# Rebalancing the expert up-products between routing and expert phases: 64 early tiles on odd indices, even/odd interleaved expert loop, deeper buffers

A Trainium2 kernel in raw Bass, reviewed for correctness before it was run.

## The reference

~~~python
import jax
import jax.numpy as jnp
from jax import lax
import numpy as np
D_MODEL = 1024
BATCH = 1
SEQ = 512
DEPTH = 1
ATT_HEADS = 8
ATT_KV_HEADS = 2
ATT_HEAD_DIM = 64
ATT_GROUP = ATT_HEADS // ATT_KV_HEADS
ATT_WIDTH = ATT_HEADS * ATT_HEAD_DIM
ATT_KV_WIDTH = ATT_KV_HEADS * ATT_HEAD_DIM
WINDOW = 128
ATT_BLOCK = 128
DN_HEADS = 4
DN_HEAD_DIM = 128
DN_WIDTH = DN_HEADS * DN_HEAD_DIM
CONV_WIDTH = 4
DN_CHUNK = 64
D_MIX = ATT_WIDTH + DN_WIDTH
IN_SPLITS = (ATT_WIDTH, ATT_KV_WIDTH, ATT_KV_WIDTH, 3 * DN_WIDTH, DN_HEADS, DN_HEADS, DN_WIDTH)
D_IN_PROJ = ATT_WIDTH + 2 * ATT_KV_WIDTH + 4 * DN_WIDTH + 2 * DN_HEADS
PEER_HEADS = 8
N_KEYS = 128
N_EXPERTS = N_KEYS * N_KEYS
PEER_QDIM = 128
PEER_HALF = PEER_QDIM // 2
PEER_TOPK = 16
PEER_TOKEN_BLOCK = 128
EPS = 1e-6
kernel_name = "hybrid_swa_sink_gdn_peer_block"
def rms_norm(x, g):
    xf = x.astype(jnp.float32)
    y = xf * lax.rsqrt(jnp.mean(xf * xf, axis=-1, keepdims=True) + EPS)
    return (y * g.astype(jnp.float32)).astype(x.dtype)
def l2norm(x):
    return x * lax.rsqrt(jnp.sum(x * x, axis=-1, keepdims=True) + EPS)
def sliding_window_sink_attention(q, k, v, sinks):
    B, S = q.shape[0], q.shape[1]
    nb = S // ATT_BLOCK
    f32 = jnp.float32
    qb = q.reshape(B, nb, ATT_BLOCK, ATT_KV_HEADS, ATT_GROUP, ATT_HEAD_DIM).astype(f32)
    def band(t):
        tb = t.reshape(B, nb, ATT_BLOCK, ATT_KV_HEADS, ATT_HEAD_DIM).astype(f32)
        prev = jnp.pad(tb[:, :-1], ((0, 0), (1, 0), (0, 0), (0, 0), (0, 0)))
        return jnp.concatenate([prev, tb], axis=2)
    kb, vb = band(k), band(v)
    s = jnp.einsum('bnqhgd,bnkhd->bnhgqk', qb, kb) * (ATT_HEAD_DIM ** -0.5)
    qi = jnp.arange(ATT_BLOCK)[:, None]
    kj = jnp.arange(2 * ATT_BLOCK)[None, :]
    rel = qi + ATT_BLOCK - kj
    in_window = (rel >= 0) & (rel < WINDOW)
    key_exists = (jnp.arange(nb)[:, None, None] > 0) | (kj[None] >= ATT_BLOCK)
    mask = in_window[None] & key_exists
    s = jnp.where(mask[None, :, None, None], s, -jnp.inf)
    sink = sinks.astype(f32).reshape(ATT_KV_HEADS, ATT_GROUP)[None, None, :, :, None, None]
    m = jnp.maximum(jnp.max(s, axis=-1, keepdims=True), sink)
    p = jnp.exp(s - m)
    denom = jnp.sum(p, axis=-1, keepdims=True) + jnp.exp(sink - m)
    o = jnp.einsum('bnhgqk,bnkhd->bnqhgd', p / denom, vb)
    return o.reshape(B, S, ATT_WIDTH)
def causal_conv_silu(x, w):
    S = x.shape[1]
    xp = jnp.pad(x, ((0, 0), (CONV_WIDTH - 1, 0), (0, 0)))
    y = sum(xp[:, j:j + S] * w[j] for j in range(CONV_WIDTH))
    return jax.nn.silu(y)
def gated_delta_rule(q, k, v, g, beta):
    B, S, H, D = q.shape
    C = DN_CHUNK
    nc = S // C
    f32 = jnp.float32
    def chunks(t):
        return t.reshape(B, nc, C, H, D).transpose(0, 3, 1, 2, 4)
    q, k, v = chunks(q), chunks(k), chunks(v)
    g = g.reshape(B, nc, C, H).transpose(0, 3, 1, 2)
    beta = beta.reshape(B, nc, C, H).transpose(0, 3, 1, 2)
    gc = jnp.cumsum(g, axis=-1)
    causal = jnp.tril(jnp.ones((C, C), dtype=bool))
    strict = jnp.tril(jnp.ones((C, C), dtype=bool), k=-1)
    diff = gc[..., :, None] - gc[..., None, :]
    decay_mat = jnp.where(causal, jnp.exp(jnp.where(causal, diff, 0.0)), 0.0)
    kb = k * beta[..., None]
    m_low = jnp.where(strict, jnp.einsum('bhncd,bhnjd->bhncj', kb, k) * decay_mat, 0.0)
    a_mat = m_low + jnp.eye(C, dtype=f32)
    rhs = jnp.concatenate([v * beta[..., None], kb * jnp.exp(gc)[..., None]], axis=-1)
    sol = lax.linalg.triangular_solve(a_mat, rhs, left_side=True, lower=True, unit_diagonal=True)
    u, w = sol[..., :D], sol[..., D:]
    qk = jnp.where(causal, jnp.einsum('bhncd,bhnjd->bhncj', q, k) * decay_mat, 0.0)
    q_dec = q * jnp.exp(gc)[..., None]
    k_dec = k * jnp.exp(gc[..., -1:] - gc)[..., None]
    chunk_decay = jnp.exp(gc[..., -1])
    def step(state, inp):
        u_c, w_c, qk_c, qd_c, kd_c, cd_c = inp
        v_new = u_c - jnp.einsum('bhcd,bhde->bhce', w_c, state)
        o_c = jnp.einsum('bhcd,bhde->bhce', qd_c, state) + jnp.einsum('bhcj,bhje->bhce', qk_c, v_new)
        state = state * cd_c[..., None, None] + jnp.einsum('bhcd,bhce->bhde', kd_c, v_new)
        return state, o_c
    xs = tuple(jnp.moveaxis(t, 2, 0) for t in (u, w, qk, q_dec, k_dec, chunk_decay))
    init = jnp.zeros((B, H, D, D), dtype=f32)
    _, o = lax.scan(step, init, xs)
    return o.transpose(1, 0, 3, 2, 4).reshape(B, S, H, D)
def peer(xn, w_q, sub_keys, u_tab, v_tab):
    B, S, D = xn.shape
    T = B * S
    xt = xn.reshape(T, D)
    q = (xt @ w_q).reshape(T, PEER_HEADS, 2, PEER_HALF)
    s = jnp.einsum('thpc,hpnc->thpn', q, sub_keys)
    s_top, i_top = lax.top_k(s, PEER_TOPK)
    cand_s = (s_top[:, :, 0, :, None] + s_top[:, :, 1, None, :]).reshape(T, PEER_HEADS, PEER_TOPK * PEER_TOPK)
    cand_i = (i_top[:, :, 0, :, None] * N_KEYS + i_top[:, :, 1, None, :]).reshape(T, PEER_HEADS, PEER_TOPK * PEER_TOPK)
    best_s, pos = lax.top_k(cand_s, PEER_TOPK)
    idx = jnp.take_along_axis(cand_i, pos, axis=-1)
    gate = jax.nn.softmax(best_s.astype(jnp.float32), axis=-1).astype(xn.dtype)
    nblk = T // PEER_TOKEN_BLOCK
    hk = PEER_HEADS * PEER_TOPK
    def block(args):
        xb, ib, gb = args
        act = jax.nn.gelu(jnp.einsum('tkd,td->tk', u_tab[ib], xb), approximate=False)
        return jnp.einsum('tk,tkd->td', act * gb, v_tab[ib])
    out = lax.map(block, (xt.reshape(nblk, PEER_TOKEN_BLOCK, D),
                          idx.reshape(nblk, PEER_TOKEN_BLOCK, hk),
                          gate.reshape(nblk, PEER_TOKEN_BLOCK, hk)))
    return out.reshape(B, S, D)
def hybrid_layer(h, norm_mix_g, w_in, att_q_norm_g, att_k_norm_g, att_sinks, att_out_norm_g,
                 dn_conv_w, dn_a_log, dn_dt_bias, dn_out_norm_g, w_out, norm_ffn_g,
                 peer_w_q, peer_sub_keys, peer_u, peer_v):
    B, S, _ = h.shape
    f32 = jnp.float32
    xn = rms_norm(h, norm_mix_g)
    proj = xn @ w_in
    offs = []
    acc = 0
    for width in IN_SPLITS[:-1]:
        acc += width
        offs.append(acc)
    q_a, k_a, v_a, qkv_d, a_d, b_d, z_d = jnp.split(proj, offs, axis=-1)
    q_a = rms_norm(q_a.reshape(B, S, ATT_HEADS, ATT_HEAD_DIM), att_q_norm_g)
    k_a = rms_norm(k_a.reshape(B, S, ATT_KV_HEADS, ATT_HEAD_DIM), att_k_norm_g)
    v_a = v_a.reshape(B, S, ATT_KV_HEADS, ATT_HEAD_DIM)
    att = sliding_window_sink_attention(q_a, k_a, v_a, att_sinks).astype(h.dtype)
    att = rms_norm(att, att_out_norm_g)
    qkv = causal_conv_silu(qkv_d.astype(f32), dn_conv_w.astype(f32))
    q_d, k_d, v_d = jnp.split(qkv, 3, axis=-1)
    shp = (B, S, DN_HEADS, DN_HEAD_DIM)
    q_d = l2norm(q_d.reshape(shp)) * (DN_HEAD_DIM ** -0.5)
    k_d = l2norm(k_d.reshape(shp))
    v_d = v_d.reshape(shp)
    g = -jnp.exp(dn_a_log.astype(f32)) * jax.nn.softplus(a_d.astype(f32) + dn_dt_bias.astype(f32))
    beta = jax.nn.sigmoid(b_d.astype(f32))
    o = gated_delta_rule(q_d, k_d, v_d, g, beta)
    o = rms_norm(o, dn_out_norm_g) * jax.nn.silu(z_d.astype(f32).reshape(shp))
    dn = o.reshape(B, S, DN_WIDTH).astype(h.dtype)
    h = h + jnp.concatenate([att, dn], axis=-1) @ w_out
    h = h + peer(rms_norm(h, norm_ffn_g), peer_w_q, peer_sub_keys, peer_u, peer_v)
    return h
def setup_inputs(seed: int = 0) -> dict:
    key = jax.random.key(seed)
    ks = jax.random.split(key, 20)
    L = DEPTH
    nrm = jax.random.normal
    dt = jnp.exp(jax.random.uniform(ks[9], (L, DN_HEADS), minval=jnp.log(1e-3), maxval=jnp.log(1e-1)))
    return {
        "x": nrm(ks[0], (BATCH, SEQ, D_MODEL), jnp.float32),
        "norm_mix_g": 1.0 + 0.02 * nrm(ks[1], (L, D_MODEL), jnp.float32),
        "w_in": nrm(ks[2], (L, D_MODEL, D_IN_PROJ), jnp.float32) * D_MODEL ** -0.5,
        "att_q_norm_g": 1.0 + 0.02 * nrm(ks[3], (L, ATT_HEAD_DIM), jnp.float32),
        "att_k_norm_g": 1.0 + 0.02 * nrm(ks[4], (L, ATT_HEAD_DIM), jnp.float32),
        "att_sinks": nrm(ks[5], (L, ATT_HEADS), jnp.float32),
        "att_out_norm_g": 1.0 + 0.02 * nrm(ks[6], (L, ATT_WIDTH), jnp.float32),
        "dn_conv_w": nrm(ks[7], (L, CONV_WIDTH, 3 * DN_WIDTH), jnp.float32) * CONV_WIDTH ** -0.5,
        "dn_a_log": jnp.log(jax.random.uniform(ks[8], (L, DN_HEADS), minval=1.0, maxval=16.0)),
        "dn_dt_bias": dt + jnp.log(-jnp.expm1(-dt)),
        "dn_out_norm_g": 1.0 + 0.02 * nrm(ks[10], (L, DN_HEAD_DIM), jnp.float32),
        "w_out": nrm(ks[11], (L, D_MIX, D_MODEL), jnp.float32) * D_MIX ** -0.5,
        "norm_ffn_g": 1.0 + 0.02 * nrm(ks[12], (L, D_MODEL), jnp.float32),
        "peer_w_q": nrm(ks[13], (L, D_MODEL, PEER_HEADS * PEER_QDIM), jnp.float32) * D_MODEL ** -0.5,
        "peer_sub_keys": nrm(ks[14], (L, PEER_HEADS, 2, N_KEYS, PEER_HALF), jnp.float32) * PEER_HALF ** -0.5,
        "peer_u": nrm(ks[15], (L, N_EXPERTS, D_MODEL), jnp.float32) * D_MODEL ** -0.5,
        "peer_v": nrm(ks[16], (L, N_EXPERTS, D_MODEL), jnp.float32) * D_MODEL ** -0.5,
    }
def reference(x, norm_mix_g, w_in, att_q_norm_g, att_k_norm_g, att_sinks, att_out_norm_g,
              dn_conv_w, dn_a_log, dn_dt_bias, dn_out_norm_g, w_out, norm_ffn_g,
              peer_w_q, peer_sub_keys, peer_u, peer_v):
    h = x
    for l in range(DEPTH):
        h = hybrid_layer(h, norm_mix_g[l], w_in[l], att_q_norm_g[l], att_k_norm_g[l], att_sinks[l],
                         att_out_norm_g[l], dn_conv_w[l], dn_a_log[l], dn_dt_bias[l], dn_out_norm_g[l],
                         w_out[l], norm_ffn_g[l], peer_w_q[l], peer_sub_keys[l], peer_u[l], peer_v[l])
    return h
_drawn_inputs = setup_inputs
def setup_inputs(seed=0):
    import zlib
    import numpy as np
    out = dict(_drawn_inputs(seed))
    spreads = {}
    factors = {'att_q_norm_g': 4.441,
     'att_k_norm_g': 5.587,
     'att_sinks': 3.416,
     'att_out_norm_g': 4.938,
     'dn_out_norm_g': 7.314,
     'norm_ffn_g': 8.0,
     'peer_w_q': 4.865,
     'peer_sub_keys': 4.872,
     'peer_u': 5.362,
     'peer_v': 4.868}
    for name, (base, spread) in spreads.items():
        noise = np.random.default_rng([zlib.crc32(name.encode()), seed]).standard_normal(out[name].shape)
        drawn = base * np.exp(spread * noise) if base else spread * noise
        out[name] = jnp.asarray(drawn.astype(out[name].dtype))
    for name, factor in factors.items():
        out[name] = (out[name] * factor).astype(out[name].dtype)
    return out
~~~

## The kernel before

This version passed the check below.

Parts that the change does not touch are left out, as marked.

~~~python
from contextlib import ExitStack
import concourse.bass as bass
from concourse import mybir
P = 128
T = 512
TB = T // P
D = 1024
KD = D // P
EPS = 1e-6
HD = 64
NH = 8
NKV = 2
GRP = NH // NKV
ATT = NH * HD
KVW = NKV * HD
DH = 128
DN = 4
DNW = DN * DH
TAPS = 4
CH = 64
CT = 3 * DN
W_TOK = ATT + 2 * KVW
# ... lines 23 to 25 left out
W_END = W_Z0 + DNW
PH = 8
NK = 128
HALF = 64
TOPK = 16
HA = PH * TOPK
PAIRS = [(0, 1, 16), (1, 1, 8), (2, 1, 5), (3, 1, 4), (4, 1, 3), (5, 3, 2), (8, 8, 1)]
NPAIR = sum(r * w for _, r, w in PAIRS)
GT = 4
NG = NK // GT
EARLY = 48
NU = 4
TD = T - P
GRP4 = 4
GJ = 2 * GT
BIG = 3.0e38
F32 = mybir.dt.float32
F32R = mybir.dt.float32r
U32 = mybir.dt.uint32
ALU = mybir.AluOpType
ACT = mybir.ActivationFunctionType
AX = mybir.AxisListType.X
def chain(eng, sem, count):
    def link(ins):
        count[0] += 1
        ins.then_inc(sem, 1)
        eng.wait_ge(sem, count[0])
    return link
class Banks:
    def __init__(self, banks, done, taken):
# ... lines 56 to 60 left out
    def n(self, name):
        return self.names.index(name)
    def bank(self, name):
        return self.banks[self.n(name) % len(self.banks)]
    def rank(self, n):
        return self.consumer[:n + 1].count(self.consumer[n])
    def wait_free(self, pe, name):
        n = self.n(name) - len(self.banks)
# ... lines 69 to 77 left out
class Memory:
    def __init__(self, nc):
        self.nc, self.live = nc, {}
    def take(self, name, shape, dt=F32, at_end=False):
        size = 4
        for n in shape[1:]:
            size *= n
        size = -(-size // 64) * 64
        at = -(-self.nc.sbuf_base // 64) * 64
        gaps = []
        for a, b in sorted(self.live.values()) + [(self.nc.sbuf_usable_end // 64 * 64, 0)]:
            if a - at >= size:
                gaps.append((at, a - size))
            at = max(at, b)
        assert gaps, (name, size, self.live)
        at = gaps[-1][1] if at_end else gaps[0][0]
        self.live[name] = (at, at + size)
        return self.nc.alloc_sbuf_tensor_at(name, shape, dt, offset=at)
    def over(self, name, shape, under):
        return self.nc.alloc_sbuf_tensor_at(name, shape, F32, offset=self.live[under][0])
    def keep(self, under, size):
        at = self.live[under][0]
        self.live[under + "_kept"] = (at, at + size)
    def drop(self, *names):
        for name in names:
            del self.live[name]
    def local(self, ctx):
        def sb(name, shape, dt=F32):
            t = self.take(name, shape, dt)
            ctx.callback(self.drop, name)
            return t
        return sb
def build_masks(nc, m, pool, made):
    link = chain(pool, made, [0])
# ... lines 112 to 118 left out
    nc.gpsimd.memset(m.att_mask[:], 0.0)
    return link
def fill_masks(nc, m, link):
    link(nc.gpsimd.memset(m.blockdiag[:], 1.0))
# ... lines 123 to 146 left out
def input_projection(nc, m, ps, sem, x, norm_mix_g, w_in, conv_w, a_log, dt_bias, q_norm_g, k_norm_g):
    NCONV = 6
# ... lines 149 to 151 left out
    NC_ = len(cols)
# ... lines 153 to 181 left out
    for b in range(TB):
        banks.add(("attq", b), "dve")
        banks.add(("attk", b), "dve")
    def last(c):
        return ("conv", c, 1) if c < NCONV else ("tokens", c, TB - 1)
    wview = w_in[0].rearrange("(k p) n -> p k n", p=P)
    with ExitStack() as ctx:
        sb = m.mem.local(ctx)
        xs = m.tok[:].rearrange("p c t -> p (c t)")[:, 0:TB * D].rearrange("p (b d) -> p b d", b=TB)
# ... lines 191 to 214 left out
        with nc.Block() as block:
# ... lines 216 to 259 left out
            def _(act):
                link = chain(act, alink, [0])
                def split_w(c):
                    act.wait_ge(w_ld[c % 2], 16 * (c // 2 + 1))
                    if c >= 2:
                        banks.wait_full(act, last(c - 2))
                    n = cols[c][1]
                    nc.scalar.activation(wh[:, c % 2, :, 0:n], wraw[:, c % 2, :, 0:n], ACT.Copy).then_inc(w_hi, 1)
# ... lines 268 to 507 left out
def delta_prepare(nc, m, ps, sem):
# ... lines 509 to 521 left out
    LV = range(1, 6)
# ... lines 523 to 534 left out
    with ExitStack() as ctx:
# ... lines 536 to 544 left out
        X, XT, WT = grow, dec, decT
# ... lines 546 to 548 left out
        with nc.Block() as block:
# ... lines 550 to 634 left out
            def _(pool):
                up = m.upper[:].unsqueeze(1).broadcast_to([P, DN, P])
                low = m.lower[:].unsqueeze(1).broadcast_to([P, DN, P])
                for b in range(TB):
                    pool.wait_ge(decays, b + 1)
                    nc.gpsimd.tensor_tensor(dec[:, b], dec[:, b], low, ALU.mult).then_inc(strict, 1)
                    nc.gpsimd.tensor_tensor(decT[:, b], decT[:, b], up, ALU.mult).then_inc(strict, 1)
                for l in range(6):
                    for b in range(TB):
# ... lines 644 to 699 left out
def mixers(nc, m, ps, sem, w_out_in, w_out, sinks, att_out_g, dn_out_g):
    NC = T // CH
# ... lines 702 to 711 left out
    with ExitStack() as ctx:
        sb = m.mem.local(ctx)
        S = sb("state", [P, 2, DN, P])
# ... lines 715 to 731 left out
        with nc.Block() as block:
# ... lines 733 to 807 left out
            def _(dve):
# ... lines 809 to 857 left out
                for c in range(NC):
# ... lines 859 to 870 left out
                    for h in range(DN):
                        nc.vector.scalar_tensor_tensor(S[:, (c + 1) % 2, h, :], S[:, c % 2, h, :],
                                                       m.egrow[:, b, h, last:last + 1],
                                                       bS[:, h * P:(h + 1) * P], ALU.mult, ALU.add).then_inc(s_new, 1)
                    if q == 0 and b:
                        att_norm(b - 1)
                        o_sum(b - 1)
# ... lines 878 to 895 left out
            def _(act):
# ... lines 897 to 903 left out
                def pT_copies(b):
                    for i in range(4):
                        act.wait_ge(p_done, 4 * b + i + 1)
                        if i == 0 and b:
                            act.wait_ge(pv_done, b)
                        out = pT[:, 4 * i:4 * i + 4, :].rearrange("p (e f) q -> p e f q", e=2)
# ... lines 910 to 930 left out
def output_projection(nc, m, ps, sem, w_out_in, early_u_in, u_t, x, norm_ffn_g, w_q, keys, h_dram):
# ... lines 932 to 948 left out
    for b in range(TB):
        for hh in range(2):
            for p in range(2):
                banks.add(("s", b, p, hh), "dve" if p else "act")
    last = [("h", 0, TB - 1), ("h", 1, TB - 1)]
    def k4(ap):
        return ap.rearrange("p (k t) -> p k t", k=4)
    def part(t, b, half):
        return t[:, 4 * half:4 * half + 4, b * P:(b + 1) * P]
    with ExitStack() as ctx:
        sb = m.mem.local(ctx)
# ... lines 960 to 964 left out
        ss = sb("h_ss", [P, TB])
        kt = m.mem.over("sub_keys", [P, PH, NK], "ffn_gain")
        w = m.w_raw
        qT = m.mem.over("qT", [P, PH, T], "mixT_hi")
        xn = m.mix
        with nc.Block() as block:
            @block.sync
            def _(sp):
                sp.dma_start(m.acc[:], x[0].rearrange("(b p) d -> p b d", p=P)).then_inc(acc_in, 16)
                for i in range(2):
                    sp.wait_ge(w_lo, i + 1)
                    v = w_q[0].rearrange("(k p) n -> p k n", p=P)
                    sp.dma_start(w[i], v[:, :, i * T:(i + 1) * T]).then_inc(w_ld[2 + i], 16)
                sp.dma_start(gain[:], norm_ffn_g[0:1, :].broadcast_to([P, D])).then_inc(g_in, 16)
                for i in range(2):
                    sp.dma_start(m.u_raw[i], u_t[NK - EARLY + i]).then_inc(early_u_in[i], 16)
                sp.wait_ge(normed, TB)
                sp.dma_start(kt[:], keys.rearrange("p (h n) -> p h n", h=PH)).then_inc(k_in, 16)
                banks.wait_taken(sp, ("h", 1, TB - 1))
                sp.dma_start(h_dram, m.acc[:]).then_inc(h_spilled, 16)
                sp.wait_ge(h_spilled, 16)
            @block.tensor
            def _(pe):
                def transposes(g, src):
                    banks.wait_free(pe, g)
# ... lines 990 to 994 left out
                def product(g, lh, ll, rh, rl):
                    banks.wait_free(pe, g)
                    for k in range(KD):
                        nc.tensor.matmul(banks.bank(g)[:], lh(k), rh(k), start=(k == 0), stop=False)
                        nc.tensor.matmul(banks.bank(g)[:], lh(k), rl(k), start=False, stop=False)
                        t = nc.tensor.matmul(banks.bank(g)[:], ll(k), rh(k), start=False, stop=(k == KD - 1))
                    t.then_inc(done, 1)
                def h_product(g):
# ... lines 1003 to 1041 left out
            def _(act):
                def split_w(i):
                    act.wait_ge(w_ld[i], 16)
                    if i >= 2:
                        banks.wait_full(act, last[i - 2])
                    nc.scalar.activation(wh[:, i % 2], w[i % 2], ACT.Copy).then_inc(w_hi, 1)
                def square(b):
# ... lines 1049 to 1137 left out
class Gathered:
    def __init__(self, nc, sem, slots, xn0, sidx, sgate, table, take):
        self.nc, self.slots, self.xn0, self.sidx, self.sgate, self.table = nc, slots, xn0, sidx, sgate, table
        self.landed = [sem(f"pair_rows{i}") for i in range(len(slots))]
        self.dots, self.gelus, self.coefs, self.summed = (sem(n) for n in (
            "pair_dots", "pair_gelus", "pair_coefs", "pair_sums"))
        self.s = take("pair_s", [P, 2 * GRP4])
# ... lines 1145 to 1147 left out
    def slot(self, k):
        return self.slots[k % len(self.slots)]
    def cols(self, g):
        return slice(GRP4 * (g % 2), GRP4 * (g % 2) + GRP4)
    def fetch(self, pool, k):
        n = len(self.slots)
# ... lines 1154 to 1163 left out
    def gelu(self, act, g):
        act.wait_ge(self.dots, GRP4 * (g + 1))
        self.nc.scalar.activation(self.g[:, self.cols(g)], self.s[:, self.cols(g)], ACT.Gelu).then_inc(self.gelus, 1)
    def add(self, dve, k):
        g, at = k // GRP4, k % (2 * GRP4)
        if k % GRP4 == 0:
            dve.wait_ge(self.gelus, g + 1)
            self.nc.vector.tensor_tensor(self.c[:, self.cols(g)], self.g[:, self.cols(g)],
                                         self.sgate[:, GRP4 * g:GRP4 * (g + 1)], ALU.mult).then_inc(self.coefs, 1)
# ... lines 1173 to 1181 left out
    def scalar_steps(self, act, steps):
        for what, k in steps:
            if what == "dot" and k % GRP4 == GRP4 - 1:
                self.gelu(act, k // GRP4)
def pair_steps(rates):
    todo = [(what, GRP4 * g + i) for g in range(HA // GRP4) for what in ("dot", "add") for i in range(GRP4)]
    places, at, due = [], 0, 0.0
    for rate in rates:
        due += rate
        here = []
        while at < len(todo) and due >= 1.0:
            what, k = todo[at]
            if what == "add" and k % GRP4 == 0 and ("dot", k + GRP4 - 1) in here:
                break
            here.append(todo[at])
            at, due = at + 1, due - 1.0
        places.append(here)
    places[-1] = places[-1] + todo[at:]
    return places
def routing(nc, m, ps, sem, u_in, next_u, u_t, gates, gelus, pairs_of_0, steps):
    done, vlink, plink = sem("rt_done"), sem("rt_dve"), sem("rt_pool")
# ... lines 1203 to 1205 left out
    u_hi, u_lo = sem("early_u_hi"), sem("early_u_lo")
    ge_out = sem("early_gelu_out")
    stored = [sem("gates_out0"), sem("gates_out1")]
    banks = Banks(ps, done, {"act": sem("rt_by_act"), "dve": sem("rt_by_dve")})
    BT = 8
    NBT = P // BT
    RING = 3
    ST = 16
    FIRST = 24
    AFTER = [()] + [tuple(range(1, NBT, 2))] * (TB - 1)
    assert FIRST + sum(len(v) for v in AFTER) == EARLY
    def early(b, k):
        if b < 0:
            return range(FIRST)
        n = FIRST + sum(len(v) for v in AFTER[:b]) + sum(i < k for i in AFTER[b])
        return range(n, n + (k in AFTER[b]))
    SMALL_AT = NBT - 2
    for n in early(-1, 0):
        banks.add(("up", n), "act")
    banks.add(("small", 1), "dve")
    for b in range(1, TB):
        for k in range(NBT):
            for i in range(BT // 4):
                banks.add(("G", b, k, i), "act")
            for n in early(b, k):
                banks.add(("up", n), "act")
            if k == SMALL_AT and b + 1 < TB:
                banks.add(("small", b + 1), "dve")
    with ExitStack() as ctx:
# ... lines 1235 to 1257 left out
        rowd = sb("row_lengths", [P, TOPK])
        u_raw = m.u_raw
        uh = sb("early_u_h", [P, 2, D], F32R)
        ul = sb("early_u_l", [P, 2, D], F32R)
        ge = sb("early_gelu", [P, TD])
        def rows(buf, off, r, w):
            return buf[:, :, off:off + r * w].rearrange("p h (r w) -> p h r w", w=w)
        def first(a, r, w):
            return top[:, 0, :, a:a + r].unsqueeze(3).broadcast_to([P, PH, r, w])
        def second(r, w):
            return top[:, 1, :, 0:w].unsqueeze(2).broadcast_to([P, PH, r, w])
        def bc(ap, n):
            return ap.broadcast_to([P, PH, n])
        def flat(t):
            return t[:].rearrange("p h a -> p (h a)")
        def u_low(on, n):
            return on.tensor_tensor(ul[:, n % 2, :], u_raw[n % NU], uh[:, n % 2, :].bitcast(F32), ALU.subtract)
        def slot(b, k):
            return (NBT * (b - 1) + k) % RING
        def wait_products(eng, b, k):
            n = NBT * (b - 1) + k - RING
            if n >= 0:
                banks.wait_full(eng, ("G", n // NBT + 1, n % NBT, BT // 4 - 1))
        with nc.Block() as block:
            @block.sync
            def _(sp):
                def load_u(n):
                    if n >= NU:
                        sp.wait_ge(u_lo, n - NU + 1)
                    sp.dma_start(u_raw[n % NU], u_t[NK - EARLY + n]).then_inc(u_in[n % NU], 16)
                for n in range(2, FIRST + NU):
                    load_u(n)
                for b in range(1, TB):
                    for k in range(NBT):
                        for n in early(b, k):
                            if n + NU < EARLY:
                                load_u(n + NU)
                            else:
                                i = n + NU - EARLY
                                sp.wait_ge(u_lo, n + 1)
                                sp.dma_start(u_raw[i], u_t[i]).then_inc(next_u[i], 16)
                        if (k + 1) * BT % ST == 0:
                            q = ((k + 1) * BT // ST - 1) % 2
                            banks.wait_taken(sp, ("G", b, k, BT // 4 - 1))
                            t0 = (b - 1) * P + (k + 1) * BT - ST
                            sp.dma_start(gates[:, :, t0:t0 + ST, :].rearrange("g i t j -> i g (t j)"),
                                         stage[:, q].rearrange("p g t j -> p g (t j)")).then_inc(stored[q], 16)
                for half in range(2):
                    sp.wait_ge(stored[half], 16 * (TD // ST // 2))
                sp.wait_ge(ge_out, 16 * EARLY)
            @block.gpsimd
            def _(pool):
# ... lines 1310 to 1325 left out
            def _(pe):
                def up(n):
                    g = ("up", n)
                    banks.wait_free(pe, g)
                    pe.wait_ge(u_lo, n + 1)
                    q = n % 2
                    for k in range(KD):
                        w = slice(k * P, (k + 1) * P)
                        nc.tensor.matmul(banks.bank(g)[:, 0:TD], uh[:, q, w], m.xh[:, k, P:], start=(k == 0), stop=False)
                        nc.tensor.matmul(banks.bank(g)[:, 0:TD], uh[:, q, w], m.xl[:, k, P:], start=False, stop=False)
                        t = nc.tensor.matmul(banks.bank(g)[:, 0:TD], ul[:, q, w], m.xh[:, k, P:], start=False,
                                             stop=(k == KD - 1))
                    t.then_inc(done, 1)
# ... lines 1339 to 1345 left out
                for n in early(-1, 0):
                    up(n)
                pairs(1)
                for b in range(1, TB):
                    for k in range(NBT):
                        n = NBT * (b - 1) + k
                        pe.wait_ge(oj_ready, n + 1)
                        for i in range(BT // 4):
# ... lines 1354 to 1361 left out
                        for n in early(b, k):
                            up(n)
                        if k == SMALL_AT and b + 1 < TB:
                            pairs(b + 1)
            @block.scalar
            def _(act):
                def split_u(n):
                    act.wait_ge(u_in[n % NU], 16 * (n // NU + 1))
                    if n >= 2:
                        banks.wait_full(act, ("up", n - 2))
                    nc.scalar.activation(uh[:, n % 2, :], u_raw[n % NU], ACT.Copy).then_inc(u_hi, 1)
                def gelu(n):
                    banks.wait_full(act, ("up", n))
                    if n:
                        act.wait_ge(ge_out, 16 * n)
                    nc.scalar.activation(ge[:], banks.bank(("up", n))[:, 0:TD],
                                         ACT.Gelu).then_inc(banks.taken["act"], 1)
                    if n + 2 < EARLY:
                        split_u(n + 2)
                    banks.wait_taken(act, ("up", n))
                    act.dma_start(gelus[n], ge[:]).then_inc(ge_out, 16)
                def exps(b):
                    act.wait_ge(subbed, b + 1)
                    nc.scalar.activation(best[:], best[:], ACT.Exp).then_inc(exped, 1)
                def gated(b, k):
                    act.wait_ge(oi_ready, NBT * (b - 1) + k + 1)
                    wait_products(act, b, k)
                    for t in range(BT):
# ... lines 1390 to 1393 left out
                def evict(b, k):
                    for i in range(BT // 4):
# ... lines 1396 to 1398 left out
                        half, q = (at // ST) % 2, (b - 1) * (P // ST) + at // ST
                        if q >= 2 and at % ST == 0:
                            act.wait_ge(stored[half], 16 * (q // 2))
                        t0 = at % ST
# ... lines 1403 to 1425 left out
            def _(dve):
                link = chain(dve, vlink, [0])
                def prepare(b, part):
# ... lines 1429 to 1456 left out
                    elif part == 5:
                        off = 0
                        for a, r, w in PAIRS:
                            t = nc.vector.tensor_tensor(rows(cand, off, r, w), first(a, r, w), second(r, w), ALU.add)
                            off += r * w
                        link(t)
# ... lines 1463 to 1522 left out
                def pairs_out(b):
                    banks.wait_full(dve, ("small", b))
                    if b >= 3:
                        dve.wait_ge(og_ready, BT // 4 * NBT * (b - 2))
                    nc.vector.tensor_copy(smallT[:, b % 2].rearrange("p i t -> p (i t)"),
                                          banks.bank(("small", b))[:, 0:3 * P]).then_inc(banks.taken["dve"], 1)
                    banks.wait_taken(dve, ("small", b))
                def one_hot(out, b, k, q):
                    return nc.vector.tensor_tensor(
                        out[:, slot(b, k)], iota[:].unsqueeze(1).broadcast_to([P, BT, NK]),
                        smallT[:, b % 2, q, k * BT:(k + 1) * BT].unsqueeze(2).broadcast_to([P, BT, NK]), ALU.is_equal)
# ... lines 1534 to 1540 left out
                def first_keys(b, k):
                    n = NBT * (b - 1) + k
                    if n >= RING:
                        dve.wait_ge(og_ready, BT // 4 * (n - RING + 1))
                    one_hot(oi, b, k, 0).then_inc(oi_ready, 1)
                for b in range(1, TB):
                    first_keys(b, 0)
                    for k in range(NBT):
                        if k + 1 < NBT:
                            first_keys(b, k + 1)
                        wait_products(dve, b, k)
                        one_hot(oj, b, k, 2).then_inc(oj_ready, 1)
                        for n in early(b, k):
                            dve.wait_ge(u_hi, n + 1)
                            u_low(nc.vector, n).then_inc(u_lo, 1)
                        if b + 1 < TB and k < 13:
                            prepare(b + 1, k)
                        if b + 1 == TB:
                            pairs_of_0.vector_steps(dve, steps[k])
                    if b + 1 < TB:
                        pairs_out(b + 1)
def experts(nc, m, ps, sem, u_in, u_t, v, gates, gelus, h_dram, out, pairs_of_0, before, steps):
    NV, NG2, NA = 3, 2, 4
    BODY = GJ
    NM = (NK - EARLY) // BODY
    NT = NK // BODY
    NMT = NM * BODY
    LAG = 2
    h_in, g_in = sem("h_again"), [sem(f"gates_in{i}") for i in range(2)]
    v_in = [sem(f"v_in{i}") for i in range(NV)]
    ge_in = [sem(f"gelu_in{i}") for i in range(NG2)]
    u_hi_ready, u_ready, v_hi_ready, v_ready = (sem(n) for n in ("u_hi_ready", "u_ready", "v_hi_ready", "v_ready"))
    up_done, gelu_done, gate_f, gate_hi, gated = (sem(n) for n in ("up_done", "gelu_done", "gate_f", "gate_hi", "gated"))
    down_done, rows_out, out_done, h_first = (sem(n) for n in ("down_done", "rows_out", "out_stored", "h_first"))
    bank_up = ps[0:2]
    bank_down = ps[2:8]
    v_rows = v[0].rearrange("(i j) d -> j i d", j=NK)
    n_before = sum(what == "dot" for place in before for what, _ in place)
    f = lambda ap: ap.bitcast(F32)
    with ExitStack() as ctx:
        sb = m.mem.local(ctx)
        u_raw = m.u_raw
        v_raw = sb("v_raw", [P, NV, D])
        u_split = sb("u_split", [P, 2 * 2, D], F32R)
        uh, ul = u_split[:, 0:2, :], u_split[:, 2:4, :]
        h = m.mem.over("h_rows", [P, TB, D], "u_split")
        vh = sb("v_hi", [P, 2, D], F32R)
        vl = sb("v_lo", [P, 2, D], F32R)
        gt = sb("gate_tiles", [P, 2, TD, GJ])
        ge = sb("gelu_tile", [P, NG2, TD])
        af = sb("act_tile", [P, TD])
        ah = sb("act_hi", [P, NA, TD], F32R)
        al = sb("act_lo", [P, NA, TD], F32R)
        with nc.Block() as block:
            @block.sync
            def _(sp):
                def load_v(n):
                    if n >= NV:
                        sp.wait_ge(v_ready, n - NV + 1)
                    sp.dma_start(v_raw[:, n % NV, :], v_rows[n]).then_inc(v_in[n % NV], 16)
                def load_gates(it):
                    if it >= 2:
                        sp.wait_ge(gate_f, (it - 1) * BODY)
                    sp.dma_start(gt[:, it % 2], gates[it]).then_inc(g_in[it % 2], 16)
                def load_u(n):
                    sp.wait_ge(u_ready, n - NU + 1)
                    sp.dma_start(u_raw[n % NU], u_t[n]).then_inc(u_in[n % NU], 16)
                def load_gelu(n):
                    sp.wait_ge(gate_f, n - NG2 + 1)
                    sp.dma_start(ge[:, n % NG2, :], gelus[n - NMT]).then_inc(ge_in[n % NG2], 16)
                load_gates(0)
                for n in range(NV):
                    load_v(n)
                load_u(NU)
                load_u(NU + 1)
                load_gates(1)
                for n in range(NK):
                    if n + NU + 2 < NMT:
                        load_u(n + NU + 2)
                    if NMT <= n + NG2 < NK:
                        load_gelu(n + NG2)
                    if n + NV < NK:
                        load_v(n + NV)
                    if n == NMT + 4:
                        sp.wait_ge(up_done, NMT)
                        sp.dma_start(h[:], h_dram).then_inc(h_in, 16)
                    if n % BODY == BODY - 1 and n // BODY + 2 < NT:
                        load_gates(n // BODY + 2)
                for b in range(TB):
                    sp.wait_ge(rows_out, b + 1)
                    sp.dma_start(out[0, b * P:(b + 1) * P, :], h[:, b, :]).then_inc(out_done, 16)
                sp.wait_ge(out_done, 16 * TB)
            @block.gpsimd
            def _(pool):
                for k in range(n_before, HA):
                    pairs_of_0.fetch(pool, k)
            @block.tensor
            def _(pe):
                def up(it, jj):
                    n = it * BODY + jj
                    pe.wait_ge(u_ready, n + 1)
                    if not (isinstance(it, int) and it == 0 and jj < 2):
                        pe.wait_ge(gelu_done, n - 1)
                    q, bank = jj % 2, bank_up[jj % 2][:, 0:TD]
                    for k in range(KD):
                        w = slice(k * P, (k + 1) * P)
                        nc.tensor.matmul(bank, uh[:, q, w], m.xh[:, k, P:], start=(k == 0), stop=False)
                        nc.tensor.matmul(bank, uh[:, q, w], m.xl[:, k, P:], start=False, stop=False)
                        t = nc.tensor.matmul(bank, ul[:, q, w], m.xh[:, k, P:], start=False, stop=(k == KD - 1))
                    t.then_inc(up_done, 1)
                def down(n, jj, first=False, last=False):
                    pe.wait_ge(gated, n + 1)
                    pe.wait_ge(v_ready, n + 1)
                    s, q = jj % NA, jj % 2
                    for o in range(6):
                        bank = bank_down[o]
                        w, c = slice(o // 2 * P, (o // 2 + 1) * P), slice(o % 2 * T, (o % 2 + 1) * T)
                        nc.tensor.matmul(bank[:], ah[:, s, w], vh[:, q, c], start=first, stop=False)
                        nc.tensor.matmul(bank[:], ah[:, s, w], vl[:, q, c], start=False, stop=False)
                        t = nc.tensor.matmul(bank[:], al[:, s, w], vh[:, q, c], start=False, stop=last)
                    t.then_inc(down_done, 1)
                def body(it):
                    for jj in range(BODY):
                        up(it, jj)
                        if jj >= LAG or not isinstance(it, int):
                            down(it * BODY + jj - LAG, jj - LAG + BODY, first=isinstance(it, int) and jj == LAG)
                body(0)
                with pe.Fori(1, NM) as it:
                    body(it)
                for n in range(NMT - LAG, NK):
                    down(n, n, last=(n == NK - 1))
            @block.scalar
            def _(act):
                def split_u(n):
                    act.wait_ge(u_in[n % NU], 16 * (n // NU + 1))
                    if n >= 2:
                        act.wait_ge(up_done, n - 1)
                    nc.scalar.activation(uh[:, n % 2, :], u_raw[n % NU], ACT.Copy).then_inc(u_hi_ready, 1)
                def split_v(n):
                    act.wait_ge(v_in[n % NV], 16 * (n // NV + 1))
                    if n >= 2:
                        act.wait_ge(down_done, n - 1)
                    nc.scalar.activation(vh[:, n % 2, :], v_raw[:, n % NV, :], ACT.Copy).then_inc(v_hi_ready, 1)
                def split_act(n):
                    act.wait_ge(gate_f, n + 1)
                    if n >= NA:
                        act.wait_ge(down_done, n - NA + 1)
                    nc.scalar.activation(ah[:, n % NA, :], af[:], ACT.Copy).then_inc(gate_hi, 1)
                split_u(0)
                split_u(1)
                for n in range(NK + 1):
                    if n:
                        split_act(n - 1)
                        pairs_of_0.scalar_steps(act, steps[n - 1])
                    if n < NMT:
                        act.wait_ge(up_done, n + 1)
                        if n >= 2:
                            act.wait_ge(gate_f, n - 1)
                        nc.scalar.activation(ge[:, n % 2, :], bank_up[n % 2][:, 0:TD], ACT.Gelu).then_inc(gelu_done, 1)
                    if n + 2 < NMT:
                        split_u(n + 2)
                    if n < NK:
                        split_v(n)
            @block.vector
            def _(dve):
                def split_u(n):
                    dve.wait_ge(u_hi_ready, n + 1)
                    nc.vector.tensor_tensor(ul[:, n % 2, :], u_raw[n % NU], f(uh[:, n % 2, :]),
                                            ALU.subtract).then_inc(u_ready, 1)
                def split_v(n):
                    dve.wait_ge(v_hi_ready, n + 1)
                    nc.vector.tensor_tensor(vl[:, n % 2, :], v_raw[:, n % NV, :], f(vh[:, n % 2, :]),
                                            ALU.subtract).then_inc(v_ready, 1)
                def gate(n):
                    if n < NMT:
                        dve.wait_ge(gelu_done, n + 1)
                    else:
                        dve.wait_ge(ge_in[n % NG2], 16 * ((n - NMT) // NG2 + 1))
                    it, jj = n // BODY, n % BODY
                    if jj == 0:
                        dve.wait_ge(g_in[it % 2], 16 * (it // 2 + 1))
                    if n:
                        dve.wait_ge(gated, n)
                    nc.vector.tensor_tensor(af[:], ge[:, n % NG2, :], gt[:, it % 2, :, jj], ALU.mult).then_inc(gate_f, 1)
                def split_act(n):
                    dve.wait_ge(gate_hi, n + 1)
                    nc.vector.tensor_tensor(al[:, n % NA, :], af[:], f(ah[:, n % NA, :]), ALU.subtract).then_inc(gated, 1)
                split_u(0)
                split_u(1)
                for n in range(NK + 1):
                    if n:
                        split_act(n - 1)
                    if n < NK:
                        gate(n)
                    if n + 2 < NMT:
                        split_u(n + 2)
                    if n < NK:
                        split_v(n)
                        pairs_of_0.vector_steps(dve, steps[n])
                dve.wait_ge(h_in, 16)
                dve.wait_ge(pairs_of_0.summed, HA)
                nc.vector.tensor_tensor(h[:, 0, :], h[:, 0, :], pairs_of_0.sums[:, 0, :], ALU.add).then_inc(h_first, 1)
                dve.wait_ge(h_first, 1)
                nc.vector.tensor_tensor(h[:, 0, :], h[:, 0, :], pairs_of_0.sums[:, 1, :], ALU.add).then_inc(rows_out, 1)
                dve.wait_ge(down_done, NK)
                for b in range(1, TB):
                    for dh in range(2):
# ... lines 1748 to 1750 left out
def hybrid_layer(nc, a, out):
    gates = nc.dram_tensor("gates", [NK // GJ, NK, TD, GJ], F32, kind="Internal").ap()
    gelus = nc.dram_tensor("early_gelus", [EARLY, P, TD], F32, kind="Internal").ap()
    h_dram = nc.dram_tensor("h_spill", [P, TB, D], F32, kind="Internal").ap()
    with ExitStack() as ctx:
        sem = lambda name: ctx.enter_context(nc.semaphore(name))
        ps = [ctx.enter_context(nc.psum_tensor(f"bank{i}", [P, 512], F32)) for i in range(8)]
# ... lines 1758 to 1798 left out
        m.xl = mem.take("x_lo", [P, KD, T], F32R, at_end=True)
        u_first = mem.take("u_raw", [P, 2, D])
        m.u_raw = [u_first[:, i, :] for i in range(2)]
        early_u_in, u_in = [[sem(f"{name}{i}") for i in range(NU)] for name in ("early_u_in", "u_in")]
        output_projection(nc, m, ps, sem, w_out_in, early_u_in, a["peer_u"], a["x"], a["norm_ffn_g"], a["peer_w_q"], a["peer_sub_keys"], h_dram)
        mem.keep("mix", 4 * D)
        mem.drop("mix", "acc")
        u_more = mem.take("u_raw_more", [P, NU - 2, D])
        m.u_raw += [u_more[:, i, :] for i in range(NU - 2)]
        rows = m.s[:].rearrange("p b q h n -> p (b q h n)").rearrange("p (i d) -> p i d", i=4)
        more = mem.take("pair_rows", [P, 2, 2 * D])
        slots = [rows[:, i] for i in range(4)] + [more[:, i] for i in range(2)]
        pairs_of_0 = Gathered(nc, sem, slots, m.mix[:, 0, :], mem.take("pair_index", [P, HA], U32)[:],
                              mem.take("pair_gate", [P, HA])[:], a["peer_uv"], mem.take)
        rates = [1.0] * (P // 8) + [2.5] * (NK - EARLY) + [0.9] * EARLY
        steps = pair_steps(rates)
        before, after = steps[:P // 8], steps[P // 8:]
        routing(nc, m, ps, sem, early_u_in, u_in, a["peer_u"], gates, gelus, pairs_of_0, before)
        experts(nc, m, ps, sem, u_in, a["peer_u"], a["peer_v"], gates, gelus, h_dram, out, pairs_of_0, before, after)
def kernel(**inputs):
    import numpy as np
    import concourse.bacc as bacc
    from concourse.bass_utils import run_bass_kernel_spmd
    a = {name: np.asarray(value) for name, value in inputs.items()}
# ... lines 1823 to 1825 left out
    a["peer_u"] = a["peer_u"][0].reshape(NK, NK, KD, P).transpose(1, 3, 2, 0).reshape(NK, P, D)
    nc = bacc.Bacc("TRN2", target_bir_lowering=False, num_devices=1)
    arrays, aps = {}, {}
    for name, value in a.items():
        value = np.ascontiguousarray(value)
        arrays["in_" + name] = value
        aps[name] = nc.dram_tensor("in_" + name, value.shape, mybir.dt.from_np(value.dtype),
                                   kind="ExternalInput").ap()
    out = nc.dram_tensor("out_0", (1, T, D), F32, kind="ExternalOutput").ap()
    hybrid_layer(nc, aps, out)
    r = run_bass_kernel_spmd(nc, [arrays], core_ids=[0])
    return r.results[0]["out_0"]
~~~

## The change

The change moves 16 more up-products into the routing phase, where the tensor engine has room, and makes the early tiles the odd ones rather than the last ones. The expert loop then alternates an even tile, computed in place, with an odd tile whose gelu is fetched from DRAM, so every trip of the PE loop carries the same load. The value-row and gelu buffers grow to four slots each, and the value split moves one step later. The per-token pair work of block 0 is spread to match the new light and heavy steps.

~~~diff
--- before.py
+++ after.py
@@ -32,9 +32,9 @@
 PAIRS = [(0, 1, 16), (1, 1, 8), (2, 1, 5), (3, 1, 4), (4, 1, 3), (5, 3, 2), (8, 8, 1)]
 NPAIR = sum(r * w for _, r, w in PAIRS)
 GT = 4
 NG = NK // GT
-EARLY = 48
+EARLY = 64
 NU = 4
 TD = T - P
 GRP4 = 4
 GJ = 2 * GT
@@ -92,10 +92,10 @@
         assert gaps, (name, size, self.live)
         at = gaps[-1][1] if at_end else gaps[0][0]
         self.live[name] = (at, at + size)
         return self.nc.alloc_sbuf_tensor_at(name, shape, dt, offset=at)
-    def over(self, name, shape, under):
-        return self.nc.alloc_sbuf_tensor_at(name, shape, F32, offset=self.live[under][0])
+    def over(self, name, shape, under, dt=F32):
+        return self.nc.alloc_sbuf_tensor_at(name, shape, dt, offset=self.live[under][0])
     def keep(self, under, size):
         at = self.live[under][0]
         self.live[under + "_kept"] = (at, at + size)
     def drop(self, *names):
@@ -976,9 +976,9 @@
                     v = w_q[0].rearrange("(k p) n -> p k n", p=P)
                     sp.dma_start(w[i], v[:, :, i * T:(i + 1) * T]).then_inc(w_ld[2 + i], 16)
                 sp.dma_start(gain[:], norm_ffn_g[0:1, :].broadcast_to([P, D])).then_inc(g_in, 16)
                 for i in range(2):
-                    sp.dma_start(m.u_raw[i], u_t[NK - EARLY + i]).then_inc(early_u_in[i], 16)
+                    sp.dma_start(m.u_raw[i], u_t[2 * i + 1]).then_inc(early_u_in[i], 16)
                 sp.wait_ge(normed, TB)
                 sp.dma_start(kt[:], keys.rearrange("p (h n) -> p h n", h=PH)).then_inc(k_in, 16)
                 banks.wait_taken(sp, ("h", 1, TB - 1))
                 sp.dma_start(h_dram, m.acc[:]).then_inc(h_spilled, 16)
@@ -1211,9 +1211,9 @@
     NBT = P // BT
     RING = 3
     ST = 16
     FIRST = 24
-    AFTER = [()] + [tuple(range(1, NBT, 2))] * (TB - 1)
+    AFTER = [()] + [tuple(range(NBT))] * 2 + [tuple(range(0, NBT, 2))]
     assert FIRST + sum(len(v) for v in AFTER) == EARLY
     def early(b, k):
         if b < 0:
             return range(FIRST)
@@ -1283,9 +1283,9 @@
             def _(sp):
                 def load_u(n):
                     if n >= NU:
                         sp.wait_ge(u_lo, n - NU + 1)
-                    sp.dma_start(u_raw[n % NU], u_t[NK - EARLY + n]).then_inc(u_in[n % NU], 16)
+                    sp.dma_start(u_raw[n % NU], u_t[2 * n + 1]).then_inc(u_in[n % NU], 16)
                 for n in range(2, FIRST + NU):
                     load_u(n)
                 for b in range(1, TB):
                     for k in range(NBT):
@@ -1294,9 +1294,9 @@
                                 load_u(n + NU)
                             else:
                                 i = n + NU - EARLY
                                 sp.wait_ge(u_lo, n + 1)
-                                sp.dma_start(u_raw[i], u_t[i]).then_inc(next_u[i], 16)
+                                sp.dma_start(u_raw[i], u_t[2 * i]).then_inc(next_u[i], 16)
                         if (k + 1) * BT % ST == 0:
                             q = ((k + 1) * BT // ST - 1) % 2
                             banks.wait_taken(sp, ("G", b, k, BT // 4 - 1))
                             t0 = (b - 1) * P + (k + 1) * BT - ST
@@ -1559,17 +1559,17 @@
                             pairs_of_0.vector_steps(dve, steps[k])
                     if b + 1 < TB:
                         pairs_out(b + 1)
 def experts(nc, m, ps, sem, u_in, u_t, v, gates, gelus, h_dram, out, pairs_of_0, before, steps):
-    NV, NG2, NA = 3, 2, 4
+    NV, NG2, NA = 4, 4, 4
     BODY = GJ
-    NM = (NK - EARLY) // BODY
     NT = NK // BODY
-    NMT = NM * BODY
+    NUP = NK - EARLY
+    assert 2 * EARLY == NK
     LAG = 2
     h_in, g_in = sem("h_again"), [sem(f"gates_in{i}") for i in range(2)]
     v_in = [sem(f"v_in{i}") for i in range(NV)]
-    ge_in = [sem(f"gelu_in{i}") for i in range(NG2)]
+    ge_in = [sem(f"gelu_in{i}") for i in range(2)]
     u_hi_ready, u_ready, v_hi_ready, v_ready = (sem(n) for n in ("u_hi_ready", "u_ready", "v_hi_ready", "v_ready"))
     up_done, gelu_done, gate_f, gate_hi, gated = (sem(n) for n in ("up_done", "gelu_done", "gate_f", "gate_hi", "gated"))
     down_done, rows_out, out_done, h_first = (sem(n) for n in ("down_done", "rows_out", "out_stored", "h_first"))
     bank_up = ps[0:2]
@@ -1603,27 +1603,30 @@
                         sp.wait_ge(gate_f, (it - 1) * BODY)
                     sp.dma_start(gt[:, it % 2], gates[it]).then_inc(g_in[it % 2], 16)
                 def load_u(n):
                     sp.wait_ge(u_ready, n - NU + 1)
-                    sp.dma_start(u_raw[n % NU], u_t[n]).then_inc(u_in[n % NU], 16)
+                    sp.dma_start(u_raw[n % NU], u_t[2 * n]).then_inc(u_in[n % NU], 16)
                 def load_gelu(n):
-                    sp.wait_ge(gate_f, n - NG2 + 1)
-                    sp.dma_start(ge[:, n % NG2, :], gelus[n - NMT]).then_inc(ge_in[n % NG2], 16)
+                    if n >= NG2:
+                        sp.wait_ge(gate_f, n - NG2 + 1)
+                    sp.dma_start(ge[:, n % NG2, :], gelus[n // 2]).then_inc(ge_in[n // 2 % 2], 16)
                 load_gates(0)
                 for n in range(NV):
                     load_v(n)
+                load_gelu(1)
+                load_gelu(3)
                 load_u(NU)
                 load_u(NU + 1)
                 load_gates(1)
                 for n in range(NK):
-                    if n + NU + 2 < NMT:
-                        load_u(n + NU + 2)
-                    if NMT <= n + NG2 < NK:
+                    if n % 2 == 0 and n // 2 + NU + 2 < NUP:
+                        load_u(n // 2 + NU + 2)
+                    if n % 2 == 1 and n + NG2 < NK:
                         load_gelu(n + NG2)
-                    if n + NV < NK:
-                        load_v(n + NV)
-                    if n == NMT + 4:
-                        sp.wait_ge(up_done, NMT)
+                    if n and n - 1 + NV < NK:
+                        load_v(n - 1 + NV)
+                    if n == NK - 1:
+                        sp.wait_ge(up_done, NUP)
                         sp.dma_start(h[:], h_dram).then_inc(h_in, 16)
                     if n % BODY == BODY - 1 and n // BODY + 2 < NT:
                         load_gates(n // BODY + 2)
                 for b in range(TB):
@@ -1636,13 +1639,13 @@
                     pairs_of_0.fetch(pool, k)
             @block.tensor
             def _(pe):
                 def up(it, jj):
-                    n = it * BODY + jj
+                    n = it * (BODY // 2) + jj // 2
                     pe.wait_ge(u_ready, n + 1)
-                    if not (isinstance(it, int) and it == 0 and jj < 2):
+                    if not (isinstance(it, int) and it == 0 and jj < 4):
                         pe.wait_ge(gelu_done, n - 1)
-                    q, bank = jj % 2, bank_up[jj % 2][:, 0:TD]
+                    q, bank = jj // 2 % 2, bank_up[jj // 2 % 2][:, 0:TD]
                     for k in range(KD):
                         w = slice(k * P, (k + 1) * P)
                         nc.tensor.matmul(bank, uh[:, q, w], m.xh[:, k, P:], start=(k == 0), stop=False)
                         nc.tensor.matmul(bank, uh[:, q, w], m.xl[:, k, P:], start=False, stop=False)
@@ -1650,25 +1653,26 @@
                     t.then_inc(up_done, 1)
                 def down(n, jj, first=False, last=False):
                     pe.wait_ge(gated, n + 1)
                     pe.wait_ge(v_ready, n + 1)
-                    s, q = jj % NA, jj % 2
+                    s, v_hi, v_lo = jj % NA, vh[:, jj % 2, :], vl[:, jj % 2, :]
                     for o in range(6):
                         bank = bank_down[o]
                         w, c = slice(o // 2 * P, (o // 2 + 1) * P), slice(o % 2 * T, (o % 2 + 1) * T)
-                        nc.tensor.matmul(bank[:], ah[:, s, w], vh[:, q, c], start=first, stop=False)
-                        nc.tensor.matmul(bank[:], ah[:, s, w], vl[:, q, c], start=False, stop=False)
-                        t = nc.tensor.matmul(bank[:], al[:, s, w], vh[:, q, c], start=False, stop=last)
+                        nc.tensor.matmul(bank[:], ah[:, s, w], v_hi[:, c], start=first, stop=False)
+                        nc.tensor.matmul(bank[:], ah[:, s, w], v_lo[:, c], start=False, stop=False)
+                        t = nc.tensor.matmul(bank[:], al[:, s, w], v_hi[:, c], start=False, stop=last)
                     t.then_inc(down_done, 1)
                 def body(it):
                     for jj in range(BODY):
-                        up(it, jj)
+                        if jj % 2 == 0:
+                            up(it, jj)
                         if jj >= LAG or not isinstance(it, int):
                             down(it * BODY + jj - LAG, jj - LAG + BODY, first=isinstance(it, int) and jj == LAG)
                 body(0)
-                with pe.Fori(1, NM) as it:
+                with pe.Fori(1, NT) as it:
                     body(it)
-                for n in range(NMT - LAG, NK):
+                for n in range(NK - LAG, NK):
                     down(n, n, last=(n == NK - 1))
             @block.scalar
             def _(act):
                 def split_u(n):
@@ -1691,17 +1695,17 @@
                 for n in range(NK + 1):
                     if n:
                         split_act(n - 1)
                         pairs_of_0.scalar_steps(act, steps[n - 1])
-                    if n < NMT:
-                        act.wait_ge(up_done, n + 1)
-                        if n >= 2:
-                            act.wait_ge(gate_f, n - 1)
-                        nc.scalar.activation(ge[:, n % 2, :], bank_up[n % 2][:, 0:TD], ACT.Gelu).then_inc(gelu_done, 1)
-                    if n + 2 < NMT:
-                        split_u(n + 2)
-                    if n < NK:
-                        split_v(n)
+                    if n < NK and n % 2 == 0:
+                        act.wait_ge(up_done, n // 2 + 1)
+                        if n >= NG2:
+                            act.wait_ge(gate_f, n - NG2 + 1)
+                        nc.scalar.activation(ge[:, n % NG2, :], bank_up[n // 2 % 2][:, 0:TD], ACT.Gelu).then_inc(gelu_done, 1)
+                        if n // 2 + 2 < NUP:
+                            split_u(n // 2 + 2)
+                    if n:
+                        split_v(n - 1)
             @block.vector
             def _(dve):
                 def split_u(n):
                     dve.wait_ge(u_hi_ready, n + 1)
@@ -1711,12 +1715,12 @@
                     dve.wait_ge(v_hi_ready, n + 1)
                     nc.vector.tensor_tensor(vl[:, n % 2, :], v_raw[:, n % NV, :], f(vh[:, n % 2, :]),
                                             ALU.subtract).then_inc(v_ready, 1)
                 def gate(n):
-                    if n < NMT:
-                        dve.wait_ge(gelu_done, n + 1)
+                    if n % 2 == 0:
+                        dve.wait_ge(gelu_done, n // 2 + 1)
                     else:
-                        dve.wait_ge(ge_in[n % NG2], 16 * ((n - NMT) // NG2 + 1))
+                        dve.wait_ge(ge_in[n // 2 % 2], 16 * (n // 4 + 1))
                     it, jj = n // BODY, n % BODY
                     if jj == 0:
                         dve.wait_ge(g_in[it % 2], 16 * (it // 2 + 1))
                     if n:
@@ -1731,12 +1735,13 @@
                     if n:
                         split_act(n - 1)
                     if n < NK:
                         gate(n)
-                    if n + 2 < NMT:
-                        split_u(n + 2)
+                    if n % 2 == 0 and n // 2 + 2 < NUP:
+                        split_u(n // 2 + 2)
+                    if n:
+                        split_v(n - 1)
                     if n < NK:
-                        split_v(n)
                         pairs_of_0.vector_steps(dve, steps[n])
                 dve.wait_ge(h_in, 16)
                 dve.wait_ge(pairs_of_0.summed, HA)
                 nc.vector.tensor_tensor(h[:, 0, :], h[:, 0, :], pairs_of_0.sums[:, 0, :], ALU.add).then_inc(h_first, 1)
@@ -1809,9 +1814,9 @@
         more = mem.take("pair_rows", [P, 2, 2 * D])
         slots = [rows[:, i] for i in range(4)] + [more[:, i] for i in range(2)]
         pairs_of_0 = Gathered(nc, sem, slots, m.mix[:, 0, :], mem.take("pair_index", [P, HA], U32)[:],
                               mem.take("pair_gate", [P, HA])[:], a["peer_uv"], mem.take)
-        rates = [1.0] * (P // 8) + [2.5] * (NK - EARLY) + [0.9] * EARLY
+        rates = [1.6] * (P // 8) + [1.0, 2.7] * EARLY
         steps = pair_steps(rates)
         before, after = steps[:P // 8], steps[P // 8:]
         routing(nc, m, ps, sem, early_u_in, u_in, a["peer_u"], gates, gelus, pairs_of_0, before)
         experts(nc, m, ps, sem, u_in, a["peer_u"], a["peer_v"], gates, gelus, h_dram, out, pairs_of_0, before, after)
~~~

## The check

The check is the build for the chip, then a run in the instruction-level simulator with its race detector on. The run must end, and the outputs must be finite and agree with the reference within bounds. The ways it can end:

A. it passes
B. a data race: two accesses to the same memory (SBUF, PSUM or DRAM) that nothing orders, a PSUM bank conflict among them
C. a semaphore race: a wait that different increments can meet, or an increment or clear that is not ordered with a wait and can change what the wait sees
D. deadlock or hang: instructions wait on each other for ever, whether the build finds the cycle, the simulator stops, or the run times out
E. NaN or inf turns up in an output or on the way
F. wrong values: finite, but they differ from the reference by more than the check allows
G. a read of memory that was never written or still holds another tile's data, or an access out of bounds
H. the build refuses the kernel: no space, an operand or instruction that the hardware rules do not allow, or a check of the builder such as low-precision accumulation
I. the chip stops the program with an error

## The review, before the run

**Early tile numbering.** `AFTER` gives 24+16+16+8 = 64, so the assert holds. Early tile n is row `2 * n + 1` in both loaders and expert tile n is row `2 * n`. `gelus[n // 2]` maps tile 1 to 0 and tile 127 to 63. The hand-over `i = n + NU - EARLY` runs 0..3 for n = 60..63. Slot i equals n % 4, and the load waits `u_lo, n + 1`. Safe.

**Routing, an up-product every step.**
- DVE at step k now needs `u_hi` from `gelu(n-2)`, two steps back instead of four.
- That gelu needs the PE product and `u_lo` of step k-2, both behind DVE by then. No cycle.
- Away from the `small` banks, each step uses three bank names, so G1 at step k reuses the bank of the up-product at k-3, which ACT takes before `G(k)`.
- `("small", b+1)` is followed by eight names before reuse; the reuse falls at (b+1, 1), after `pairs_out`.
- The ACT main loop is not shown. It must take banks in name order, which rules out a late gelu.

**Gelu slots (`NG2` = 4).**
- Even tiles use slots 0 and 2 from ACT; odd tiles use 1 and 3 from DMA.
- Both writers wait `gate_f >= n-3`, so `gate(n-4)` has read the slot.
- `ge_in[n // 2 % 2]` reaches `16 * (n // 4 + 1)`: tile 1 gives 16, tile 5 gives 32 on semaphore 0.
- Load 5 waits `gate_f` 2, which follows the wait on load 1. So two DMAs never share a count in flight, the hazard the Trainium skill describes in its DMA page.

**Up-products in the loop.**
- n = 4·it + jj//2, and the bank and `uh` slot are jj//2 % 2 = n % 2.
- `gelu_done >= n-1` frees the bank, and is skipped only for n = 0 and 1.
- `split_u(m)` waits `up_done >= m-1`; `load_u(n)` waits `u_ready >= n-3`. SP issues 4 and 5 up front, then 6..63 in the loop. Safe.

**Down-products.** Body 0 covers 0..5, Fori(1, 16) covers 6..125 and the tail covers 126 and 127. Slots (jj+6) % 4 and parity agree with n. `first` fires once, at tile 0; `last` at 127.

**Value rows.** Load m (m ≥ 4) is issued at SP step m-3 after `v_ready >= m-3`. `split_v(m)` runs at step m+1 on ACT and DVE and waits `down_done >= m-1`. The last, 127, runs at n = 128 on both engines.

**Deadlock in the expert loop.** ACT at even n waits `up_done` n/2+1. PE reaches that product after `down(n-3)`, which needs only DVE step n-2. SP step n needs DVE step n, while its loads serve step n+4 or later. Gate loads wait for `gate_f` n+1 and serve n+9. No cycle.

**h over `u_split`.** The load moved to n = 127 behind `up_done >= 64`. That orders it after every PE read and, through `u_ready`, after every split. Both are 16 KiB.

**Pair schedule.** `before` yields 25 steps, 13 dots, leaving group 3 open across the phases; `n_before` is counted, not fixed. The last dots of groups 0..2 fall at places 2, 7 and 12, with adds starting one place later, the same distance as before. The rate list has 16+128 entries and totals 262.4, enough for 256 steps. The routing fetch code is hidden, but `before` is passed to it.

**Space.** `v_raw` grows by 4 KiB and `gelu_tile` by 3 KiB. Experts locals come to about 91.5 KiB. The persistent tiles visible or inferred (x_hi, x_lo, u_raw, scores, pair rows, sums, kept mix) come to about 109–113 KiB. The Trainium skill's SBUF page gives about 208 KiB usable, so it fits by a few KiB. Fragmentation under first fit cannot be closed from the text. The unused `dt` argument of `over` hints at pressure here. This place deserves the least trust.

**Numerics.** The products, the splits and the accumulation order over tiles are unchanged.

Chances: A 79%, B 4%, C 2%, D 5%, E 1%, F 2%, G 1%, H 6%, I 0%.
Forecast: A

## The result

The version passed the check. It also gave the right result on a Trainium2 chip.

## Why

The check passed, so every access met a sufficient order in the simulator. The text shows most of that order; the routing ACT main loop, `fetch` and some allocations are left out.

**Gelu tiles, two kinds of writer.** ACT writes even tiles to slots 0 and 2 of `ge`, and DMA writes odd tiles to slots 1 and 3. Both wait for `gate_f` to reach `n - NG2 + 1`, that is n-3, which means `gate(n-4)` has read the slot. Odd loads alternate semaphores through `ge_in[n // 2 % 2]`. Load 5 follows `gate_f` of 2, which follows `gate(1)`, which had waited for 16 on that semaphore. So one semaphore never has two loads in flight.

The old-looking index `n % 2` would be 1 for every odd tile. Loads 1 and 3 would then share a count, and a wait could be met by increments of either (not run). The Trainium skill's DMA page describes that hazard.

**h over `u_split`.** The load overwrites the `uh` and `ul` tiles. It waits `sp.wait_ge(up_done, NUP)`, so all 64 up-products have finished reading. Its place matters as much as its wait. Up-product 63 needs `load_u(63)`, which SP issues at n = 114. Had the h load stayed at its old step, n = NMT + 4 = 84 with the earlier `NMT` of 80, SP would wait there for up-product 63. The load that product needs would stand later in SP's own code, so the run would hang (not run). At `n == NK - 1` every SP load of `u` is behind it.

**PE against ACT and DVE.** The product of even tile t stands at trip position t, after `down(t-3)`. That down needs DVE step t-2. ACT's gelu of t waits for that product and, from t = 4 on, for `gate_f` of t-3, which DVE reaches at step t-4. `split_v(n - 1)` at step n waits for `down(n-3)`, which stands before the next tile's work in PE order. No engine waits for something that stands behind its own waiter.

**Slots inside the `Fori`.** Trip numbers in the loop are registers, so slots come from `jj`. Tile n = 8·it + jj - 2 uses `jj - LAG + BODY`, which agrees modulo 4 and modulo 2. Up-products use `jj // 2 % 2`, which equals n % 2 for n = 4·it + jj//2. Keeping `jj % 2` there would have sent every even tile to bank 0 and `uh` slot 0, while ACT and DVE alternate; ACT would then read every other product from a bank that the product had not written (not run).

**Index mapping.** Early tile n reads row `2 * n + 1`, expert up-product n reads `2 * n`, and tile n's stored gelu is `gelus[n // 2]`. The hand-over loads `u_t[2 * i]` for i of 0 to 3. All four loaders of `u_t` had to change together: one left unchanged would load wrong rows without going out of bounds, and it would take the comparison with the reference to show it (not run).

**Routing.** With an up-product every step in two blocks, each step uses three bank names over eight banks (four where it also takes a `small` bank), and `Banks` orders each reuse. That this holds through the hidden ACT loop is shown by the pass alone.

**Space.** The experts locals come to 91.5 KiB per partition, 7 KiB more than before. The build accepted them; the remaining margin is not shown.

Whether the rebalancing saves time is also not shown.

## On a chip

On the chip a DMA runs on up to 16 engines that finish separately, so two loads in flight on one semaphore can meet a wait too early (the Trainium skill's DMA page). The code's alternating `ge_in` and per-slot `v_in` and `u_in` avoid that, and the run on the chip gave the right result. How often the chip was run, and with what timing margin, is not shown.

## The review in hindsight

The forecast was right. The deciding step was the wait-by-wait account of the expert loop: "PE reaches that product after `down(n-3)`, which needs only DVE step n-2", together with the two-semaphore count for odd gelu tiles and the late h load behind `up_done >= 64`.

Two statements are slightly loose. "followed by eight names before reuse" should say that the eighth name is the reuse; the place it gives, (b+1, 1), is correct. "two steps back instead of four" holds for the two dense blocks only; in the last block, early tiles come every other step, so the distance grows back to four there. Both err without harm.

The review also did not trace SP in routing, where two `load_u` calls rather than one now stand before each gate store in the two dense blocks. A short count closes it: ACT's eviction at step 2q waits for a store SP issues at step 2q-3, which needs DVE's `u_lo` and ACT's own eviction of that step, both earlier than step 2q. The space estimate was rightly marked as the least certain place.

## What to carry to other kernels

When tiles are renumbered between two phases, check every loader, store and slot index against one mapping, and inside a runtime loop check that the static slot agrees with the tile number on each trip. When a buffer is overlaid late, check where the load stands in its own queue as well as its wait: a queue must not wait for work whose inputs it issues further down. When buffers alternate between a compute writer and DMA, count each DMA semaphore so that two transfers never share one in flight where a wait takes only part of their total.
